# A change to a kernel

A Trainium2 kernel in raw Bass. Each change is traced through the code before it is run; then its result is given, and at the end why.

## The inputs

From the reference program:

~~~python
D_MODEL = 1024
BATCH = 1
SEQ = 256
DEPTH = 1
CHUNK = 64
Q_BLOCK = 128
SB_HEADS = 8
SB_HEAD_DIM = D_MODEL // SB_HEADS
SB_WIDTH = SB_HEADS * SB_HEAD_DIM
RET_HEADS = 4
RET_KEY_DIM = D_MODEL // RET_HEADS
RET_VAL_DIM = D_MODEL // RET_HEADS
RET_QK_WIDTH = RET_HEADS * RET_KEY_DIM
RET_WIDTH = RET_HEADS * RET_VAL_DIM
ROPE_BASE = 10000.0
EPS = 1e-6
SPLIT_SIZES = (SB_WIDTH, SB_WIDTH, SB_WIDTH, SB_WIDTH,
               RET_QK_WIDTH, RET_QK_WIDTH, RET_WIDTH, RET_WIDTH,
               D_MODEL, D_MODEL)
IN_COLS = sum(SPLIT_SIZES)
SPLIT_POINTS = tuple(int(v) for v in np.cumsum(SPLIT_SIZES)[:-1])
MLA_HEADS = 8
QK_NOPE = 64
QK_ROPE = 32
QK_HEAD = QK_NOPE + QK_ROPE
V_HEAD = 64
Q_LORA = 256
KV_LORA = 128
ROPE_THETA = 10000.0
RWKV_HEADS = 8
RWKV_HEAD = 64
RWKV_DIM = RWKV_HEADS * RWKV_HEAD
DECAY_LORA = 64
AAA_LORA = 64
GATE_LORA = 128
GN_EPS = 64e-5
PEER_HEADS = 8
N_KEYS = 128
N_EXPERTS = N_KEYS * N_KEYS
D_KEY = 256
HALF_KEY = D_KEY // 2
TOPK = 16
def setup_inputs(seed=0):
    out = dict(first_inputs(seed))
    for name, value in second_inputs(seed + 1).items():
        if name != "x":
            out[name + "_2"] = value
    return out
def setup_inputs(seed=0):
    import zlib
    import numpy as np
    out = dict(_drawn_inputs(seed))
    spreads = {}
    factors = {'b_merge': 8.0,
     'sb_q_gain': 8.0,
     'sb_k_gain': 8.0,
     'ret_out_gain': 3.529,
     'norm_mix_2': 5.083,
     'q_a_norm_2': 64.0,
     'w_uq_2': 17.644,
     'kv_a_norm_2': 64.0,
     'q_norm_2': 64.0,
     'k_norm_2': 64.0,
     'w_decay_up_2': 64.0,
     'w_aaa_up_2': 3.545,
     'aaa_base_2': 5.002,
     'k_k_2': 64.0,
     'k_a_2': 7.525,
     'r_k_2': 4.091,
     'ln_x_w_2': 64.0,
     'ln_x_b_2': 200.0,
     'norm_ffn_2': 39.168,
     'w_ukv_2': 5.022,
     'w_o_mla_2': 4.987,
     'decay_base_2': 8.0,
     'w_query_2': 8.0,
     'sub_keys1_2': 8.0,
     'sub_keys2_2': 8.0,
     'expert_down_2': 8.0,
     'expert_up_2': 8.0}
    for name, (base, spread) in spreads.items():
        noise = np.random.default_rng([zlib.crc32(name.encode()), seed]).standard_normal(out[name].shape)
        drawn = base * np.exp(spread * noise) if base else spread * noise
        out[name] = __import__('jax').numpy.asarray(drawn.astype(out[name].dtype))
    for name, factor in factors.items():
        out[name] = (out[name] * factor).astype(out[name].dtype)
    return out
~~~

## The kernel

This version passes the check below. Parts that the changes do not touch are left out, as marked.

~~~python
from contextlib import ExitStack
import numpy as np
import concourse.bass as bass
from concourse import mybir
from concourse.alu_op_type import AluOpType as ALU
F32 = mybir.dt.float32
I32 = mybir.dt.int32
U32 = mybir.dt.uint32
F32R = mybir.dt.float32r
ACT = mybir.ActivationFunctionType
AX = mybir.AxisListType.X
P = 128
S = 256
TT = S // P
D = 1024
KT = D // P
CW = 512
# ... lines 18 to 25 left out
N_KEYS, PEER_H, TOPK = 128, 8, 16
# ... lines 27 to 30 left out
HALF = [slice(0, 64), slice(64, 128)]
T01, T1 = slice(0, 2 * P), slice(2 * P, 3 * P)
def constants():
# ... lines 34 to 38 left out
    tok = np.arange(S, dtype=np.float32)[:, None]
    inv = np.float32(10000.0) ** (-np.arange(0, RET_D, 2, dtype=np.float32) / np.float32(RET_D))
    ang = (tok * inv[None, :]).astype(np.float32).astype(np.float64).reshape(TT, P, RET_D // 2)
    c["cos"] = np.cos(ang).transpose(1, 0, 2).reshape(P, -1)
    c["sin"] = np.sin(ang).transpose(1, 0, 2).reshape(P, -1)
    full = np.arange(S)
# ... lines 45 to 71 left out
    at, where = 0, {}
# ... lines 73 to 76 left out
class Banks:
    def __init__(self):
        self.used, self.at = [0] * 8, {}
    def use(self, key, b):
        assert key not in self.at, key
        self.at[key] = (b, self.used[b])
        self.used[b] += 1
        return self.at[key]
# ... lines 85 to 94 left out
def program(nc, ctx, I, out):
    pe, v, a, g, sp = nc.tensor, nc.vector, nc.scalar, nc.gpsimd, nc.sync
    def sem(name):
        return ctx.enter_context(nc.semaphore(name))
    psum = Banks()
    full = [sem(f"bank{b}_full") for b in range(8)]
    free = [sem(f"bank{b}_free") for b in range(8)]
# ... lines 102 to 108 left out
    squared, rooted, normed, h_biased = sem("squared"), sem("rooted"), sem("normed"), sem("h_biased")
# ... lines 110 to 155 left out
    bank = [ctx.enter_context(nc.psum_tensor(f"bank{b}", [P, CW], F32)).ap() for b in range(8)]
    def fill(key, b):
        b, n = psum.use(key, b)
        if n:
            pe.wait_ge(free[b], n)
        return bank[b]
    def filled(key):
        return full[psum.at[key][0]]
    def emptied(key):
        return free[psum.at[key][0]]
    def held(eng, key):
        b, n = psum.at[key]
        eng.wait_ge(full[b], n + 1)
        return bank[b]
    def clear(eng, key):
        b, n = psum.at[key]
        eng.wait_ge(free[b], n + 1)
    side_next, block_next = [0], [0]
    def side(key):
        side_next[0] += 1
        return fill(key, 4 + (side_next[0] - 1) % 4)
    ident = carve("ident", P)
    hT_at = cursor[0]
    hT = carve("hT", KT, S)
    hT_flat = hT.rearrange("p k n -> p (k n)")
    slot_at = cursor[0]
    slot = [carve(f"slot{j}", KT * CW) for j in range(2)]
    stat = carve("stat", 192)
    col = carve("col", 3)
    cT, cs = carve("cT", KT), carve("cs", KT)
    gain1 = carve("gain1", KT)
    modT = carve("modT", 8, KT)
# ... lines 188 to 194 left out
        at, n = where[name]
# ... lines 196 to 204 left out
    chunks += [(("out2", c), I["w_out_2"][0], c * CW, CW) for c in range(2)]
    chunks += [(("query", c), I["w_query_2"][0], c * CW, CW) for c in range(4)]
    chunk_at = {name: i for i, (name, *_) in enumerate(chunks)}
    chunk_end = {}
    def chunk_view(name):
        i = chunk_at[name]
        n, k = chunks[i][3], chunks[i][1].shape[0] // P
        return slot[i % 2][:, 0:k * n].rearrange("p (k n) -> p k n", k=k)
# ... lines 213 to 224 left out
    ada_w = [P1[:, j, M1:M2 + 1, :].rearrange("p g d -> p (g d)").rearrange("p (k n) -> p k n", k=KT) for j in range(2)]
# ... lines 226 to 241 left out
    oaT, obT = carve("oaT", KT, S), carve("obT", KT, S)
# ... lines 243 to 266 left out
    latT = carve("latT", 3, S)
# ... lines 268 to 279 left out
    omT = hT_flat[:, 0:4 * S].rearrange("p (k n) -> p k n", k=4)
# ... lines 281 to 292 left out
    arT = carve("arT", 4, 2, S)
    betaT, kappaT = carve("betaT", 4, S), carve("kappaT", 4, S)
    ldT, gdT = carve("ldT", 2, S), carve("gdT", S)
    WT = carve("WT", 4, S)
# ... lines 297 to 306 left out
    g_ = P2[:, :, MLA_IN + RD:MLA_IN + 2 * RD]
    NM = P2[:, :, MLA_IN + 2 * RD:MLA_IN + 3 * RD]
    rho = NM
    NMv = NM.rearrange("p t (h n) -> p t h n", h=RH)
    vh = v_.rearrange("p t (h n) -> p t h n", h=RH)
    cursor[0] = temps
    AT, BT, D1, D2, XI, YI, T1_ = (carve(n, TT, RH, RN) for n in ("AT", "BT", "D1", "D2", "XI", "YI", "T1_"))
    cursor[0] = temps
    ysq, yT, aside2 = carve("ysq", TT, RD), carve("yT", 4, S), carve("aside2", TT, D)
    merged2 = P2[:, :, GATES:GATES + D]
    odds = [range(q, RH, 2) for q in range(2)]
    ks, bonus, ys = stat[:, 64:80], stat[:, 80:96], stat[:, 96:112]
    ksv, ysv, bonus_h = (x.rearrange("p (t h) -> p t h", t=TT) for x in (ks, ys, bonus))
    def gate2(i, t, at):
        return P2[:, t, GATES + i * D + at.start:GATES + i * D + at.stop]
    def both(x):
        return x.unsqueeze(1).broadcast_to([P, TT, RD])
    def by_head(x):
        return x.rearrange("p t (h d) -> p t h d", h=RH)
    def each(x):
        return x.unsqueeze(3).broadcast_to([P, TT, RH, RN])
    def mask(x, n=RH):
        return x.unsqueeze(1).broadcast_to([P, n, RN])
    def chunk(t, cp):
        return slice((2 * t + cp) * RN, (2 * t + cp + 1) * RN)
    down_tile = [slot[0][:, j * D:(j + 1) * D] for j in range(3)]
    coeff = [slot[0][:, 3 * D + j * S:3 * D + (j + 1) * S] for j in range(4)]
    up_tile = [slot[1][:, j * D:(j + 1) * D] for j in range(4)]
    cursor[0] = slot_at + 4 * KT * CW
    up_low = [carve(f"up_low{j}", D) for j in range(4)]
    cursor[0] = hT_at
    hT_low = carve("hT_low", KT, S)
    cursor[0] = lasting_top
    dT_low, dT_high, up_hi = [], [], [None] * 4
    for j in range(3):
        dT_low.append(carve(f"dT_low{j}", KT, P))
        dT_high.append(carve(f"dT_high{j}", KT, P))
    hT_high = carve("hT_high", KT, S)
    A_high = [carve(f"A_high{j}", S) for j in range(4)]
    TH = TT * PEER_H
    gates, places = carve("gates", TH, TOPK), carve("places", TH, TOPK, dt=I32)
    gelu_at = cursor[0]
    G = carve("G", N_KEYS, S)
    cursor[0] = gelu_at
    A_low = [carve(f"A_low{n}", S) for n in range(N_KEYS)]
    for j, at in enumerate((4 * 4 * D, 5 * 4 * D, 0, 4 * D)):
        cursor[0] = lasting_top + at
        up_hi[j] = carve(f"up_high{j}", D)
    C_dram = nc.dram_tensor("c_dram", [N_KEYS * N_KEYS * S, 1], F32, kind="Internal").ap()
    turn_banks = ((4, 5), (0, 1), (2, 3))
    KEPT = 64
    HALVES, PAIRS = 4, 2
    cursor[0] = gelu_at + 4 * KEPT * S
    iota, tokens = carve("iota_keys", P), carve("tokens", TT)
    keys, keysT = carve("keys", 2, P), carve("keysT", 2, P)
    qT, sc = carve("qT", 2 * PEER_H, S), carve("sc", TH, 2, N_KEYS)
    peer_tmp = carve("peer_tmp", TT, D)
    s_now, s_rest = carve("s_now", HALVES, N_KEYS), carve("s_rest", HALVES, N_KEYS)
    best, which = carve("best", HALVES, TOPK), carve("which", HALVES, TOPK, dt=U32)
    cand, cand_rest = carve("cand", PAIRS, TOPK, TOPK), carve("cand_rest", PAIRS, TOPK * TOPK)
    best_sum, which_sum = carve("best_sum", PAIRS, TOPK), carve("which_sum", PAIRS, TOPK, dt=U32)
    TP = TT * PAIRS
    top_v, top_at = carve("top_v", TP, TOPK), carve("top_at", TP, TOPK, dt=U32)
    top_key = carve("top_key", TP, 2, TOPK, dt=U32)
    gate_norm = carve("gate_norm", TP)
    rank_u, rank = carve("rank_u", 2, TP, TOPK, dt=U32), carve("rank", 2, TP, TOPK)
    key_of, sel_key = carve("key_of", 2, TP, TOPK), carve("sel_key", 2, TP, TOPK)
    eq = [carve(f"eq{x}", TP, TOPK, TOPK) for x in range(2)]
    cursor[0] = gelu_at
    X_back, gt_back, scaled = carve("X_back", TT, D), carve("gt_back", D), carve("scaled", TT, D)
    def pe_turn(tag, tiles, size=4):
        for k in range(0, len(tiles), size):
            b = fill((tag, k // size), 4 + (k // size) % 4)
            for n in range(size):
                m = pe.transpose(b[:, n * P:(n + 1) * P], tiles[k + n], ident)
            m.then_inc(filled((tag, k // size)), 1)
    def pe_features(tag, tmp, base, t):
        pe.wait_ge(normed, base + t + 1)
        for k in range(0, KT, 4):
            b = fill((tag, t, k // 4), 4 + 2 * t + k // 4)
# ... lines 387 to 407 stand in the diff
            r = row_at[x]
            row = fill(("ada", r), 4 + r % 2)[0:1, :]
            pe.wait_ge(ada_summed, 2 * r + 2)
            pe.matmul(row, lhsT=col[:, 0:1], rhs=ada_acc[r % 2], start=True, stop=True).then_inc(filled(("ada", r)), 1)
    def pe_sb_turn(i, j):
        b = fill(("sbT", i, j), 4 + j)
        pe.wait_ge(sb_normed, 2 * i + j + 1)
        for qk in range(2):
            for t in range(TT):
                m = pe.transpose(b[:, (2 * qk + t) * P:(2 * qk + t + 1) * P], sb_n[j][:, t, qk, :], ident)
        m.then_inc(filled(("sbT", i, j)), 1)
    def pe_sb_score(i, j):
        z, q, k = fill(("sbz", i, j), 6 + j), sb_T[j][:, 0, :], sb_T[j][:, 1, :]
        clear(pe, ("sbT", i, j))
        pe.matmul(z[:, T01], lhsT=k[:, 0:P], rhs=q, start=True, stop=False, skip_group_check=True)
        pe.matmul(z[:, T1], lhsT=k[:, P:], rhs=q[:, P:], start=False, stop=False,
                  skip_group_check=True).then_inc(filled(("sbz", i, j)), 1)
    def pe_sb_keep(i, j):
        z = fill(("sbk", i, j), 6 + j)
        pe.matmul(z[:, T01], lhsT=negtri, rhs=sb_p[j][:, T01], start=False, stop=False, skip_group_check=True)
        pe.matmul(z[:, P:2 * P], lhsT=negones, rhs=sb_p[j][:, T1], start=False, stop=False, skip_group_check=True)
        pe.matmul(z[:, T1], lhsT=negtri, rhs=sb_p[j][:, T1], start=False, stop=True,
                  skip_group_check=True).then_inc(filled(("sbk", i, j)), 1)
    def pe_sb_weigh(i, j):
        o, w = fill(("sbo", i, j), 6 + j), sb_w[j]
        x = [P1[:, t, V_, (2 * i + j) * SB_D:(2 * i + j + 1) * SB_D] for t in range(TT)]
        pe.wait_ge(sb_weights, 2 * i + j + 1)
        pe.matmul(o[:, 0:P], lhsT=w[:, 0:P], rhs=x[0], start=True, stop=True)
        pe.matmul(o[:, P:2 * P], lhsT=w[:, P:2 * P], rhs=x[0], start=True, stop=False)
        pe.matmul(o[:, P:2 * P], lhsT=w[:, T1], rhs=x[1], start=False, stop=True).then_inc(filled(("sbo", i, j)), 1)
    def pe_ret_turn(i, j):
        pe.wait_ge(ret_rotated, 2 * i + j + 1)
        for qk in range(2):
            b = fill(("retT", i, j, qk), 4 + 2 * j + qk)
            for h in range(2):
                for t in range(TT):
                    m = pe.transpose(b[:, (2 * h + t) * P:(2 * h + t + 1) * P], ret_n[j][:, t, qk, h, :], ident)
            m.then_inc(filled(("retT", i, j, qk)), 1)
    def pe_ret_score(i, j):
        z, q, k = fill(("retz", i, j), 4 + 2 * j), ret_T[j][:, 0], ret_T[j][:, 1]
        clear(pe, ("retT", i, j, 1))
        for h in range(2):
            pe.matmul(z[:, T01], lhsT=k[:, h, 0:P], rhs=q[:, h, :], start=(h == 0), stop=False, skip_group_check=True)
            m = pe.matmul(z[:, T1], lhsT=k[:, h, P:], rhs=q[:, h, P:], start=False, stop=(h == 1), skip_group_check=True)
        m.then_inc(filled(("retz", i, j)), 1)
    def pe_ret_weigh(i, j):
        o, w = fill(("reto", i, j), 5 + 2 * j), ret_w[j]
        x = [P1[:, t, RV, (2 * i + j) * RET_D:(2 * i + j + 1) * RET_D] for t in range(TT)]
        clear(pe, ("retz", i, j))
        pe.matmul(o[:, 0:RET_D], lhsT=w[:, 0:P], rhs=x[0], start=True, stop=True)
        pe.matmul(o[:, RET_D:], lhsT=w[:, P:2 * P], rhs=x[0], start=True, stop=False)
        pe.matmul(o[:, RET_D:], lhsT=w[:, T1], rhs=x[1], start=False, stop=True).then_inc(filled(("reto", i, j)), 1)
    def pe_first_block():
        pe.wait_ge(start_in, 48)
        for t in range(TT):
            pe_features("h1", P1[:, :, Q_, :], 0, t)
        for t in range(TT):
            for k in range(2):
                clear(pe, ("h1", t, k))
        pe.wait_ge(constants_set, 3)
        for x in range(40):
            for i in range(4):
                step = {1: pe_sb_turn, 2: pe_sb_score, 4: pe_sb_keep, 5: pe_sb_weigh}.get(x - SB[i])
                if step == pe_sb_turn and i == 0:
                    pe.wait_ge(first_in, 16 * 9)
                if step:
                    step(i, 0)
                    step(i, 1)
            for i in range(2):
                step = {2: pe_ret_turn, 3: pe_ret_score, 4: pe_ret_weigh}.get(x - RET[i])
                if step:
                    step(i, 0)
                    step(i, 1)
            if x == 39:
                for j in range(2):
                    clear(pe, ("sbo", 3, j))
                pe_turn("oaT", tiles_of(P1[:, :, G_, :]))
            pe_block(("in", x // 2), hT, x % 2)
            pe_ada_row(x)
    def pe_merge():
        b = side(("modT",))
# ... lines 489 to 492 left out
        for c in range(2):
            for t in range(TT):
                pe_block(("sb", c), oaT, t)
# ... lines 496 to 499 left out
        for c in range(2):
            for t in range(TT):
                pe_block(("ret", c), obT, t)
# ... lines 503 to 506 left out
        pe_block(("out", 0), hT, 0)
        pe_block(("out", 1), hT, 0)
        pe_block(("out", 0), hT, 1)
        pe_features("h2", P2[:, :, 0:D], 2, 0)
        pe_block(("out", 1), hT, 1)
    def pe_mla_turn(i, j):
        b = fill(("mlaT", i, j), 4 + j)
# ... lines 514 to 518 left out
    def pe_mla_score(i, j):
        z, T = fill(("mlaz", i, j), 4 + j), mla_T[j][0:QH].rearrange("p a n -> p (a n)")
# ... lines 521 to 523 left out
    def pe_mla_keys(i, j):
        b = fill(("mlak", i, j), 4 + j)
# ... lines 526 to 529 left out
    def pe_mla_weigh(i, j):
        o, w = fill(("mlao", i, j), 4 + j), mla_s[j]
# ... lines 532 to 535 left out
    def pe_mla():
        pe.wait_ge(h_biased, 2)
        pe_block(("mla",), hT, 0)
        pe_block(("rw", 0), hT, 0)
        pe_features("h2", P2[:, :, 0:D], 2, 1)
        pe.wait_ge(h_biased, 4)
        pe_block(("mla",), hT, 1)
        pe_block(("rw", 0), hT, 1)
        pe.wait_ge(lat_normed, 4)
        pe_turn("latT", tiles_of(lat), size=3)
        for t in range(TT):
            pe_block(("rw", 1), hT, t)
# ... lines 548 to 551 left out
        for half in range(2):
            for t in range(TT):
                pe_sums(("uq", half, t), latT, w_uq[:, :, half * n:(half + 1) * n], t)
        for half in range(2):
            for t in range(TT):
                pe_sums(("ukv", half, t), latT[:, 2:3, :], w_ukv[:, :, half * CW:(half + 1) * CW], t)
        for j in (2, 3):
            for t in range(TT):
                pe_block(("rw", j), hT, t)
        for i in range(2):
            for q, step in enumerate((None, pe_mla_turn, pe_mla_score, pe_mla_keys)):
# ... lines 563 to 565 left out
                pe_block(("gate", 2 * i + q // 2), hT, q % 2)
# ... lines 567 to 571 left out
    def pe_rwkv():
        for j, n in ((3, 256), (1, CW), (0, CW), (2, CW)):
            for t in range(TT):
                clear(pe, ("rw", j, 0, t))
                b = side(("shift", j, t))
                at = slice(MLA_IN + j * CW, MLA_IN + j * CW + n)
# ... lines 578 to 582 left out
        for t in range(TT):
            b, x = side(("ldT", t)), RW[:, t, 3 * RD:]
# ... lines 585 to 588 left out
        for w in range(2):
            for t in range(TT):
                if w == 0:
                    clear(pe, ("ldT", t))
                tok = slice(t * P, (t + 1) * P)
                pe.matmul(side(("low", t, w)), lhsT=ldT[0:65, w, tok], rhs=lora[0:65, w, :], start=True,
                          stop=True).then_inc(filled(("low", t, w)), 1)
        for t in range(TT):
            clear(pe, ("low", t, 0))
            pe.matmul(side(("upto", t)), lhsT=upto, rhs=sg[:, t, :], start=True,
                      stop=True).then_inc(filled(("upto", t)), 1)
            pe.matmul(side(("below", t)), lhsT=below, rhs=sg[:, t, :], start=True,
                      stop=True).then_inc(filled(("below", t)), 1)
        b = side(("gend",))
# ... lines 603 to 607 left out
        for t in range(TT):
            pe.matmul(side(("gateup", t)), lhsT=gdT[:, t * P:(t + 1) * P], rhs=w_gate, start=True,
# ... lines 610 to 615 left out
        for t in range(TT):
# ... lines 617 to 619 left out
            for q in range(2):
                b = fill(("xi", t, q), 4 + 2 * t + q)
# ... lines 622 to 630 left out
    def pe_pairs(tag, src, t, banks):
        for q in range(2):
            b = fill((tag, t, q), banks[q])
# ... lines 634 to 639 left out
    def pe_invert():
        for i in range(5):
            for t in range(TT):
                b = fill(("n", i, t), 4 + t)
# ... lines 644 to 654 left out
            for t in range(TT):
                bx, by = fill(("x", i, t), t) if i < 4 else None, fill(("y", i, t), 2 + t)
                clear(pe, ("n", i, t))
                for h in range(RH):
                    for rows in HALF:
                        at = slice(h * RN, (h + 1) * RN)
# ... lines 661 to 668 left out
    def pe_states():
        side_next[0] = 0
        for t in range(TT):
            b = side(("bv", t))
            for h in range(RH):
                for rows in HALF:
                    m = pe.matmul(b[rows, h * RN:(h + 1) * RN], lhsT=BT[rows, t, h, :], rhs=vh[rows, t, h, :],
                                  start=True, stop=True)
            m.then_inc(filled(("bv", t)), 1)
            for cp in range(2):
                b = side(("w", t, cp))
                for h in range(RH):
                    m = pe.matmul(b[HALF[h % 2], h // 2 * RN:(h // 2 + 1) * RN],
                                  lhsT=alpha[HALF[cp], t, h * RN:(h + 1) * RN], rhs=YI[HALF[cp], t, h, :],
                                  start=True, stop=True)
                m.then_inc(filled(("w", t, cp)), 1)
            b = side(("u0", t))
            clear(pe, ("bv", t))
            for h in range(RH):
                for rows in HALF:
                    m = pe.matmul(b[rows, h * RN:(h + 1) * RN], lhsT=YI[rows, t, h, :], rhs=T1_[rows, t, h, :],
                                  start=True, stop=True)
            m.then_inc(filled(("u0", t)), 1)
        for t in range(TT):
            for cp in range(2):
                clear(pe, ("w", t, cp))
        for c in range(4):
            t, rows = c // 2, HALF[c % 2]
            for q in range(2):
                b = side(("ws", c, q))
                pe.wait_ge(state_ready, c + 1)
                for h in odds[q]:
                    m = pe.matmul(b[rows, h // 2 * RN:(h // 2 + 1) * RN], lhsT=WT[HALF[q], h // 2, chunk(t, c % 2)],
                                  rhs=states[HALF[q], c, h // 2, :], start=True, stop=True)
                m.then_inc(filled(("ws", c, q)), 1)
            if c == 3:
                break
            b = side(("s", c))
            for q in range(2):
                clear(pe, ("ws", c, q))
            for h in range(RH):
                o = b[HALF[h % 2], h // 2 * RN:(h // 2 + 1) * RN]
                at = slice(h * RN, (h + 1) * RN)
                pe.matmul(o, lhsT=kappa[rows, t, at], rhs=v_[rows, t, at], start=True, stop=False)
                m = pe.matmul(o, lhsT=beta[rows, t, at], rhs=U[rows, t, at], start=False, stop=True)
            m.then_inc(filled(("s", c)), 1)
        for q in range(2):
            clear(pe, ("ws", 3, q))
        for t in range(TT):
            b = side(("yd", t))
            for h in range(RH):
                for rows in HALF:
                    at = slice(h * RN, (h + 1) * RN)
                    pe.matmul(b[rows, at], lhsT=D1[rows, t, h, :], rhs=U[rows, t, at], start=True, stop=False)
                    m = pe.matmul(b[rows, at], lhsT=D2[rows, t, h, :], rhs=v_[rows, t, at], start=False, stop=True)
            m.then_inc(filled(("yd", t)), 1)
            for q in range(2):
                b = side(("ys", t, q))
                for h in odds[q]:
                    for cp in range(2):
                        m = pe.matmul(b[HALF[cp], h // 2 * RN:(h // 2 + 1) * RN],
                                      lhsT=arT[HALF[q], h // 2, 1, chunk(t, cp)],
                                      rhs=states[HALF[q], 2 * t + cp, h // 2, :], start=True, stop=True)
                m.then_inc(filled(("ys", t, q)), 1)
    def pe_mix():
        for k in range(2):
            clear(pe, ("omT", k))
        for part in range(2):
            for t in range(TT):
                pe_block(("o_mla",), omT, t, part, 2)
        pe.wait_ge(y_done, 1)
        pe_turn("yT", tiles_of(y))
        for k in range(2):
            clear(pe, ("yT", k))
        for part in range(2):
            for t in range(TT):
                pe_block(("o_rwkv",), yT, t, part, 2)
        pe.wait_ge(merged_half, 8)
        pe_turn("m2T", tiles_of(merged2))
        for k in range(4):
            clear(pe, ("m2T", k))
# ... lines 750 to 791 stand in the diff
        pe.matmul(o, lhsT=lhs_high.bitcast(F32R), rhs=rhs.bitcast(F32R), start=False, stop=False,
                  skip_group_check=True)
        return pe.matmul(o, lhsT=lhs.bitcast(F32R), rhs=rhs_high.bitcast(F32R), start=False, stop=stop,
                         skip_group_check=True)
    def pe_tile_turn(n):
        pe.wait_ge(down_in[n % 3], 16 * (n // 3 + 1))
        for k4 in range(2):
            b = fill(("turn", n, k4), turn_banks[n % 3][k4])
            for k in range(4):
                m = pe.transpose(b[:, k * P:(k + 1) * P], down_tile[n % 3][:, (4 * k4 + k) * P:(4 * k4 + k + 1) * P], ident)
            m.then_inc(filled(("turn", n, k4)), 1)
    def pe_tile_down(n):
        b = fill(("down", n), 6 + n % 2)[:, 0:S]
        clear(pe, ("turn", n, 0))
        clear(pe, ("turn", n, 1))
        for k in range(KT):
            m = pe_three(b, dT_low[n % 3][:, k, :], dT_high[n % 3][:, k, :], hT_low[:, k, :], hT_high[:, k, :],
                         k == 0, k == KT - 1)
        m.then_inc(filled(("down", n)), 1)
    def pe_tile_up(p):
        pe.wait_ge(weighed, p + 1)
        pe.wait_ge(up_split, p + 1)
        for t in range(TT):
            for half in range(2):
                at = slice(half * CW, (half + 1) * CW)
                m = pe_three(bank[2 * t + half], A_low[p][:, t * P:(t + 1) * P], A_high[p % 4][:, t * P:(t + 1) * P],
                             up_low[p % 4][:, at], up_hi[p % 4][:, at], p == 0, p == N_KEYS - 1)
        m.then_inc(tile_done, 1)
    def pe_experts():
        pe.wait_ge(h_low_ready, 1)
        pe_tile_turn(0)
        pe_tile_turn(1)
        for n in range(N_KEYS):
            if n + 2 < N_KEYS:
                pe_tile_turn(n + 2)
            pe_tile_down(n)
        for b in range(4):
            fill(("acc", b), b)
        for p in range(N_KEYS):
            pe_tile_up(p)
    pe_first_block()
    pe_merge()
    pe_mla()
    pe_rwkv()
    pe_invert()
    pe_states()
    pe_mix()
    pe_query()
    pe_experts()
    def v_turn(tag, dst, n, size=4):
        for k in range(0, n, 2):
            b = held(v, (tag, k))
            v.tensor_copy(dst(k * size, size), b[:, 0:size * P].rearrange("p (k n) -> p k n", k=size)
                          ).then_inc(emptied((tag, k)), 1)
    def by_tile(dst, n):
        return lambda k, c: dst[:, k % n:k % n + c, (k // n) * P:(k // n + 1) * P]
    def v_rstd(dst, sums, count):
        v.wait_ge(count[0], count[1])
        v_own.settle(v.reciprocal(dst, sums))
    def v_norm(tmp, base, t):
        r = stat[:, 2 + t:3 + t]
        v_rstd(r, r, (rooted, base + t + 1))
        v.tensor_scalar(tmp[:, t, :], X[:, t, :], r, None, ALU.mult).then_inc(normed, 1)
    def v_features(tag, gain, bias, t):
        for k in range(2):
            key, to = (tag, t, k), hT[:, 4 * k:4 * k + 4, t * P:(t + 1) * P]
            b = held(v, key).rearrange("p (k n) -> p k n", k=4)
            v.tensor_tensor(to, b, over_tokens(gain, 4 * k, 4), ALU.mult).then_inc(emptied(key), 1)
            if bias is not None:
                clear(v, key)
                v.tensor_tensor(to, to, over_tokens(bias, 4 * k, 4), ALU.add).then_inc(h_biased, 1)
    def v_take(key, dst):
        b = held(v, key)
        v.tensor_copy(dst, b[:, 0:dst.shape[1]]).then_inc(emptied(key), 1)
    def v_ada_sum(x):
        if x in ada_at:
            p = ada_at[x]
            r = p // 2
            acc, w = ada_acc[r % 2][:, p % 2 * AW:(p % 2 + 1) * AW], ada_w[p % 2]
            v.wait_ge(ada_in[p % 2], 16 * (r + 1))
# ... lines 872 to 874 left out
            for k in range(1, KT):
                m = v.scalar_tensor_tensor(acc, w[:, k, :], cs[:, k:k + 1], acc, ALU.mult, ALU.add)
                if k < KT - 1:
# ... lines 878 to 907 left out
    def v_sb_score(i, j):
        z = bank[6 + j]
# ... lines 910 to 939 left out
    def v_first_block():
# ... lines 941 to 950 left out
        for x in range(40):
# ... lines 952 to 980 left out
            if x == 39:
                v_turn("oaT", by_tile(oaT, KT), 4)
# ... lines 983 to 985 left out
    def v_gated(name, part, t, gate, to, merged, aside, count):
        at = slice(part * CW, (part + 1) * CW)
        key = name
        if t == 0:
            b = held(v, key)
            m = v.tensor_tensor(to[:, t, at], b, gate(t, at), ALU.mult)
            m.then_inc(emptied(key), 1)
            clear(v, key)
        else:
            clear(v, key)
            m = v.tensor_tensor(to[:, t, at], aside[:, t, at], gate(t, at), ALU.mult)
            if merged is not None:
                v_own.settle(m)
        if merged is not None:
            v.tensor_tensor(merged[:, t, at], merged[:, t, at], aside[:, t, at], ALU.add).then_inc(merged_half, 1)
        elif t == 1:
            m.then_inc(count, 1)
    def v_merge():
# ... lines 1004 to 1030 left out
        v_turn("obT", by_tile(obT, KT), 4)
# ... lines 1032 to 1034 left out
        v_turn("mT", by_tile(hT, KT), 4)
        for c in range(2):
            at = slice(c * CW, (c + 1) * CW)
# ... lines 1038 to 1105 left out
    def v_mla_score(i, j):
# ... lines 1107 to 1109 left out
        for t, at in enumerate((slice(0, P), slice(P, 3 * P))):
# ... lines 1111 to 1122 left out
    def v_mla():
# ... lines 1124 to 1133 left out
        for half in range(2):
            v_take(("uq", half, 0), Qm[:, 0, half * n:(half + 1) * n])
        for half in range(2):
            v_take(("ukv", half, 0), KVm[:, 0, half * CW:(half + 1) * CW])
        for half in range(2):
            clear(v, ("uq", half, 1))
            clear(v, ("ukv", half, 1))
# ... lines 1141 to 1149 left out
        for dst, src, f, x, n, at in ((qh, Qv, 0, q_gain[:, 0:NOPE], NOPE, 0), (qh, Qv, 1, q_gain[:, NOPE:], ROPE, NOPE),
                                      (kh, KVv, 2, k_gain[:, 0:NOPE], NOPE, 0)):
# ... lines 1152 to 1287 left out
    def v_mix():
# ... lines 1289 to 1302 left out
        for part in range(2):
            for t in range(TT):
                v_gated(("o_mla", part, t), part, t, lambda t, at: gate2(0, t, at), merged2, None, aside2, aside_free)
        for part in range(2):
            for t in range(TT):
                v_gated(("o_rwkv", part, t), part, t, lambda t, at: gate2(1, t, at), aside2, merged2, aside2, None)
        v_turn("m2T", by_tile(hT, KT), 4)
        for c in range(2):
            at = slice(c * CW, (c + 1) * CW)
            b = held(v, ("out2", c, 0, 0))
            v.tensor_tensor(aside2[:, 0, at], b, gt[:, at], ALU.mult).then_inc(emptied(("out2", c, 0, 0)), 1)
            clear(v, ("out2", c, 0, 0))
            v.tensor_tensor(X[:, 0, at], X[:, 0, at], aside2[:, 0, at], ALU.add).then_inc(x_half, 1)
        v_norm(peer_tmp, 4, 0)
        for c in range(2):
            at = slice(c * CW, (c + 1) * CW)
            if c:
                v_features("h3", modT[:, 7, :], modT[:, 3, :], 0)
            clear(v, ("out2", c, 0, 1))
# ... lines 1322 to 1328 left out
    def v_query():
        v_norm(peer_tmp, 4, 1)
        v_features("h3", modT[:, 7, :], modT[:, 3, :], 1)
        b = held(v, ("keysT",))
        v.tensor_copy(keysT, b[:, 0:2 * P].rearrange("p (k n) -> p k n", k=2)).then_inc(emptied(("keysT",)), 1)
        v.wait_ge(h_biased, 8)
        v_high(hT_high, hT).then_inc(h_high_ready, 1)
# ... lines 1336 to 1349 left out
    def v_top(c, t, part):
        sums = cand.rearrange("p o a b -> p o (a b)")
        if part == 0:
            clear(v, ("score", c, t))
# ... lines 1354 to 1356 left out
        elif part == 1:
            v_set_aside(range(HALVES), s_now, best, which, s_rest)
        elif part == 2:
            v_eight(range(HALVES), s_rest, best, 8)
            v_places(range(HALVES), best, which, s_rest)
        elif part == 3:
# ... lines 1363 to 1365 left out
            v_eight(range(PAIRS), sums, best_sum, 0)
            v_set_aside(range(PAIRS), sums, best_sum, which_sum, cand_rest)
        else:
            v_eight(range(PAIRS), cand_rest, best_sum, 8)
            v_places(range(PAIRS), best_sum, which_sum, cand_rest)
            rows = slice(PAIRS * t, PAIRS * (t + 1))
# ... lines 1372 to 1379 left out
    def v_picks(c, part):
        g4 = gates[:, TP * c:TP * (c + 1), :]
        if part == 0:
# ... lines 1383 to 1389 left out
        elif part == 1:
            v_match(0)
            v_keys(0)
        elif part == 2:
            v.tensor_reduce(sel_key[:, 0], eq[0], AX, ALU.add)
            v_match(1)
        elif part == 3:
            v_keys(1)
            v_own.settle(v.tensor_reduce(sel_key[:, 1], eq[1], AX, ALU.add))
        else:
            v_own.settle(v.scalar_tensor_tensor(rank[:, 0], sel_key[:, 0], float(N_KEYS), sel_key[:, 1], ALU.mult, ALU.add))
            for t in range(TT):
                rows = slice(PAIRS * t, PAIRS * (t + 1))
                v.tensor_scalar(places[:, TP * c + PAIRS * t:TP * c + PAIRS * (t + 1), :], rank[:, 0, rows, :], float(S),
# ... lines 1404 to 1408 left out
    def v_tile_turn(n):
        for k4 in range(2):
            key, at = ("turn", n, k4), slice(4 * k4, 4 * k4 + 4)
            b = held(v, key).rearrange("p (k n) -> p k n", k=4)
            v.wait_ge(down_high, 2 * n + k4 + 1)
            v_low(dT_low[n % 3][:, at, :], b, dT_high[n % 3][:, at, :]).then_inc(emptied(key), 1)
    def v_choose():
        for t in range(TT):
            for part in range(5):
                v_top(0, t, part)
        for part in range(5):
            v_picks(0, part)
        held(v, ("query", 3, 0, 1))
        v_low(hT_low, hT, hT_high).then_inc(h_low_ready, 1)
        for c in range(1, 4):
            for t in range(TT):
                for part in range(5):
                    v_top(c, t, part)
                    v_tile_turn(15 * (c - 1) + 5 * t + part)
            for part in range(5):
                v_picks(c, part)
                v_tile_turn(15 * (c - 1) + 10 + part)
# ... lines 1431 to 1443 left out
    def v_experts():
# ... lines 1445 to 1456 left out
        for t in range(TT):
            for half in range(2):
                at = slice(half * CW, (half + 1) * CW)
                v_own.settle(v.tensor_tensor(scaled[:, t, at], bank[2 * t + half], gt_back[:, at], ALU.mult))
# ... lines 1461 to 1473 left out
    def a_take(key, dst):
        b = held(a, key)
        a.copy(dst, b[:, 0:dst.shape[1]]).then_inc(emptied(key), 1)
# ... lines 1477 to 1481 left out
    def a_root(dst, sums, n, eps_col, count):
        a.activation(dst, sums, ACT.Sqrt, bias=col[:, eps_col:eps_col + 1], scale=1.0 / n).then_inc(count, 1)
# ... lines 1484 to 1535 left out
    def a_first_block():
# ... lines 1537 to 1543 left out
        for x in range(40):
# ... lines 1545 to 1575 left out
            if x == 39:
                a_turn("oaT", by_tile(oaT, KT), 4)
# ... lines 1578 to 1581 left out
    def a_merge():
# ... lines 1583 to 1592 left out
        a_turn("obT", by_tile(obT, KT), 4)
# ... lines 1594 to 1596 left out
        a_turn("mT", by_tile(hT, KT), 4)
# ... lines 1598 to 1635 left out
    def a_mla_score(i, j):
        for t, at in enumerate((slice(0, P), slice(P, 3 * P))):
# ... lines 1638 to 1644 left out
    def a_mla():
# ... lines 1646 to 1657 left out
        for half in range(2):
            a_take(("uq", half, 1), Qm[:, 1, half * n:(half + 1) * n])
        for half in range(2):
            a_take(("ukv", half, 1), KVm[:, 1, half * CW:(half + 1) * CW])
        for half in range(2):
            for t in range(TT):
                clear(a, ("uq", half, t))
                clear(a, ("ukv", half, t))
# ... lines 1666 to 1724 left out
    def a_mix():
# ... lines 1726 to 1730 left out
        for part in range(2):
            a_take(("o_mla", part, 1), aside2[:, 1, part * CW:(part + 1) * CW])
        for part in range(2):
            a.wait_ge(aside_free, 2 + part + 1)
            a_take(("o_rwkv", part, 1), aside2[:, 1, part * CW:(part + 1) * CW])
        a_turn("m2T", by_tile(hT, KT), 4)
        a.wait_ge(x_half, 2)
        a_squares(peer_tmp, 4, 0)
        for c in range(2):
            a_take(("out2", c, 0, 1), aside2[:, 1, c * CW:(c + 1) * CW])
    def a_query():
        a.wait_ge(x_added, 4)
        a_squares(peer_tmp, 4, 1)
# ... lines 1744 to 1748 left out
        for c in range(4):
            for t in range(2):
                b = held(a, ("query", c, 0, t))
                a.copy(qT[:, 4 * c + 2 * t:4 * c + 2 * t + 2, :], b.rearrange("p (a n) -> p a n", a=2)
                       ).then_inc(emptied(("query", c, 0, t)), 1)
            for t in range(TT):
                b = held(a, ("score", c, t))
                a.copy(sc[:, 4 * c + 2 * t:4 * c + 2 * t + 2], b.rearrange("p (h a n) -> p h a n", h=2, a=2)
                       ).then_inc(emptied(("score", c, t)), 1)
# ... lines 1758 to 1763 left out
    def a_tile_turn(n):
        if n > 2:
            held(a, ("down", n - 3))
        for k4 in range(2):
            key, at = ("turn", n, k4), slice(4 * k4, 4 * k4 + 4)
            b = held(a, key).rearrange("p (k n) -> p k n", k=4)
            a.copy(dT_high[n % 3][:, at, :].bitcast(F32R), b).then_inc(down_high, 1)
    def a_tile_gelu(n):
        b = held(a, ("down", n))[:, 0:S]
# ... lines 1773 to 1859 left out
    def s_chunks():
        for i, (name, w, c0, n) in enumerate(chunks):
            if i > 1:
# ... lines 1863 to 1865 left out
                held(sp, chunk_end[chunks[i - 2][0]])
            sp.dma_start(chunk_view(name), w[:, c0:c0 + n].rearrange("(k p) n -> p k n", p=P)).then_inc(chunk_in[i % 2], 16)
# ... lines 1868 to 1870 left out
            if name == ("o_rwkv",):
                sp.wait_ge(zeros_set, 1)
                sp.dma_start(C_dram.rearrange("(p a b) o -> p a (b o)", p=P, b=CW),
                             zeros.unsqueeze(1).broadcast_to([P, N_KEYS * S // CW, CW])).then_inc(zeroed, 16)
# ... lines 1875 to 1882 left out
    def s_coeff(p):
        if p > 3:
            sp.wait_ge(gated, p - 3)
        sp.dma_start(coeff[p % 4], C_dram[p * P * S:(p + 1) * P * S].rearrange("(e n) o -> e (n o)", n=S)
                     ).then_inc(coeff_in[p % 4], 16)
    def s_experts():
        held(sp, ("query", 3, 0, 0))
        held(sp, ("query", 3, 0, 1))
# ... lines 1891 to 1907 left out
        for t in range(TT):
            for half in range(2):
                at = slice(half * CW, (half + 1) * CW)
                sp.wait_ge(scaled_ready, 2 * t + half + 1)
# ... lines 1912 to 1916 left out
def kernel(**inputs):
# ... lines 1918 to 1929 left out
    I["x_dram"] = nc.dram_tensor("x_dram", [S, D], F32, kind="Internal").ap()
    I["mod_dram"] = nc.dram_tensor("mod_dram", [1, 6 * D], F32, kind="Internal").ap()
    out = nc.dram_tensor("out_dram", [1, S, D], F32, kind="ExternalOutput").ap()
    build(nc, I, out)
    return run_bass_kernel_spmd(nc, [arrays], core_ids=[0]).results[0]["out_dram"]
~~~

## The check

Each version is built for the chip and then run in the instruction-level simulator with its race detector on. The run must end, and the outputs must be finite and agree with the reference within bounds. A version can fail by a data race, a semaphore race, a deadlock, NaN or inf, wrong values, a read of memory that it has not written, or a refusal by the build. The simulator fills memory that was never written with NaN and refuses most reads of bytes that still belong to an earlier tile.

## Change 1, to the kernel above

~~~diff
--- before.py
+++ after.py
@@ -387,21 +387,23 @@
             for n in range(4):
                 m = pe.transpose(b[:, n * P:(n + 1) * P], tmp[:, t, (k + n) * P:(k + n + 1) * P], ident)
             m.then_inc(filled((tag, t, k // 4)), 1)
-    def pe_sums(key, lhs, w, t):
+    def pe_sums(key, lhs, w, t, aside=None):
         b = block_next[0]
         block_next[0] = (b + 1) % 4
         sums = fill(key, b)[:, 0:w.shape[2]]
         for k in range(w.shape[1]):
+            if aside and k == 6:
+                aside()
             m = pe.matmul(sums, lhsT=lhs[:, k, t * P:(t + 1) * P], rhs=w[:, k, :],
                           start=(k == 0), stop=(k == w.shape[1] - 1))
         m.then_inc(filled(key), 1)
-    def pe_block(name, lhs, t, part=0, parts=1):
+    def pe_block(name, lhs, t, part=0, parts=1, aside=None):
         i = chunk_at[name]
         if t == 0 and part == 0:
             pe.wait_ge(chunk_in[i % 2], 16 * (i // 2 + 1))
         w = chunk_view(name)
         n = w.shape[2] // parts
-        pe_sums((*name, part, t), lhs, w[:, :, part * n:(part + 1) * n], t)
+        pe_sums((*name, part, t), lhs, w[:, :, part * n:(part + 1) * n], t, aside)
         chunk_end[name] = (*name, part, t)
     def pe_ada_row(x):
         if x in row_at:
@@ -750,42 +752,56 @@
         pe_block(("out2", 0), hT, 0)
         pe_block(("out2", 1), hT, 0)
         pe_block(("out2", 0), hT, 1)
-        pe_features("h3", peer_tmp, 4, 0)
-        pe_block(("out2", 1), hT, 1)
+        pe_block(("out2", 1), hT, 1, aside=lambda: pe_features("h3", peer_tmp, 4, 0))
     def pe_query():
-        pe_features("h3", peer_tmp, 4, 1)
-        b = fill(("keysT",), 4)
+        b = fill(("keysT",), 6)
         pe.wait_ge(peer_in, 64)
         for k in range(2):
             m = pe.transpose(b[:, k * P:(k + 1) * P], keys[:, k, :], ident)
         m.then_inc(filled(("keysT",)), 1)
+        pe.wait_ge(h_biased, 6)
+        for c in range(2):
+            pe_query_half(c, 0)
+        pe_features("h3", peer_tmp, 4, 1)
         pe.wait_ge(h_biased, 8)
-        for c in range(4):
-            name = ("query", c)
-            w = chunk_view(name)
+        for c in range(2):
+            pe_query_half(c, 1)
+        clear(pe, ("keysT",))
+        for c in range(2):
+            pe_score(c)
+        for c in (2, 3):
+            pe_query_half(c, None)
+            pe_score(c)
+    def pe_query_half(c, half):
+        name = ("query", c)
+        w = chunk_view(name)
+        tok = slice(0, S) if half is None else slice(half * P, (half + 1) * P)
+        if half != 1:
             pe.wait_ge(chunk_in[chunk_at[name] % 2], 16 * (chunk_at[name] // 2 + 1))
-            for t in range(2):
+        for t in range(2):
+            if half != 1:
                 b = block_next[0]
                 block_next[0] = (b + 1) % 4
-                sums = fill((*name, 0, t), b).rearrange("p (a n) -> p a n", a=2)
+                fill((*name, 0, t), b)
+            sums = bank[psum.at[(*name, 0, t)][0]].rearrange("p (a n) -> p a n", a=2)
+            for k2 in range(2):
+                for k in range(KT):
+                    m = pe.matmul(sums[:, k2, tok], lhsT=w[:, k, (2 * t + k2) * P:(2 * t + k2 + 1) * P], rhs=hT[:, k, tok],
+                                  start=(k == 0), stop=(k == KT - 1))
+            if half != 0:
+                m.then_inc(filled((*name, 0, t)), 1)
+        chunk_end[name] = (*name, 0, 1)
+    def pe_score(c):
+        for t in range(2):
+            clear(pe, ("query", c, 0, t))
+        for t in range(TT):
+            b = side(("score", c, t))
+            o = b.rearrange("p (h a n) -> p h a n", h=2, a=2)
+            for h in range(2):
                 for k2 in range(2):
-                    for k in range(KT):
-                        m = pe.matmul(sums[:, k2, :], lhsT=w[:, k, (2 * t + k2) * P:(2 * t + k2 + 1) * P], rhs=hT[:, k, :],
-                                      start=(k == 0), stop=(k == KT - 1))
-                m.then_inc(filled((*name, 0, t)), 1)
-            chunk_end[name] = (*name, 0, 1)
-            for t in range(2):
-                clear(pe, (*name, 0, t))
-            if c == 0:
-                clear(pe, ("keysT",))
-            for t in range(TT):
-                b = side(("score", c, t))
-                o = b.rearrange("p (h a n) -> p h a n", h=2, a=2)
-                for h in range(2):
-                    for k2 in range(2):
-                        m = pe.matmul(o[:, h, k2, :], lhsT=qT[:, 4 * c + 2 * h + k2, t * P:(t + 1) * P],
-                                      rhs=keysT[:, k2, :], start=True, stop=True)
-                m.then_inc(filled(("score", c, t)), 1)
+                    m = pe.matmul(o[:, h, k2, :], lhsT=qT[:, 4 * c + 2 * h + k2, t * P:(t + 1) * P],
+                                  rhs=keysT[:, k2, :], start=True, stop=True)
+            m.then_inc(filled(("score", c, t)), 1)
     def pe_three(o, lhs, lhs_high, rhs, rhs_high, start, stop):
         pe.matmul(o, lhsT=lhs_high.bitcast(F32R), rhs=rhs_high.bitcast(F32R), start=start, stop=False,
                   skip_group_check=True)
~~~

### Trace

1. Hunks in order.
- `pe_sums` and `pe_block` gain `aside`, a callable run before the matmul with `k == 6`; the group's bank is one of 0..3.
- `pe_mix`: `pe_features("h3", peer_tmp, 4, 0)` (banks 4 and 5, waits `normed`) moves inside the group of `("out2", 1)` with t = 1.
- `pe_query`: the `keysT` transposes move from after the h3 t = 1 features to before them, and from bank 4 to bank 6. A wait on `h_biased` 6 is added. Query chunks 0 and 1 are split into token halves around the h3 t = 1 features.
- New `pe_query_half` (banks 0..3, `hT`, `chunk_in`, `full`) and `pe_score` (`side`, banks 4..7, `qT`, `keysT`).
- No hunk touches the vector, scalar or sync programs.

2. Is a transpose inside an open out2 group harmful? The group sits in a bank from `block_next`, 0..3. `pe_features` fills `4 + 2 * t + k // 4`, which is 4 and 5 for t = 0. By the Trainium skill's PSUM page, a first matmul's clearing of written-bits covers only the bank holding its output, in the quadrants written, so the open sum keeps its bits. `out2` has D = 1024 rows, so k = 0..7 and k = 6 is reached once.

3. Can that aside wait for its own group? `pe.wait_ge(normed, base + t + 1)` asks for 5. `v_norm(peer_tmp, 4, 0)` follows the loop over `("out2", c, 0, 0)`, whose groups were issued earlier. The scalar side waits `x_half` 2, made in that same loop, then runs `a_squares(peer_tmp, 4, 0)`. Nothing printed there needs `("out2", 1, 0, 1)`. On the vector queue, c = 0 first waits for `("out2", 0, 0, 1)` to be cleared; that group is complete and the scalar engine takes it. Then `v_features("h3", ..., 0)` drains banks 4 and 5, so this part proceeds.

4. `hT` under the aside: `v_features` for t = 0 writes columns 0..127. The matmuls k = 6 and 7 still to run have t = 1 and read columns 128..255. The t = 0 reads of both out2 chunks precede the transposes on the tensor queue, and the tensor engine page has matmuls start and complete in program order. The columns are disjoint for the remainder.

5. Split query groups: half 0 writes `sums[:, 0, 0:128]` and `sums[:, 1, 0:128]`; half 1 writes the columns 128..255 of each. Each of the four groups in a bank runs k = 0..7 to its stop before the next starts, so a later `start` clears bits but no data, and no unfinished sum is hit. `fill` is called only when `half != 1`, so the key is used once; `filled` is incremented only when `half != 0`. For chunks 0 and 1, four keys take the four block banks in turn. The scalar copy waits for the full increment, after half 1. The h3 t = 0 bias adds bring `h_biased` to 6 (2 and 4 are the h2 levels that `pe_mla` waits for, two increments per t), matching the new wait before half 0.

6. Now `keysT` in bank 6. `fill(("keysT",), 6)` gives it some turn n of bank 6: `psum.at = (6, n)`, and `used[6]` becomes n + 1. The last earlier holder of bank 6 among the printed lines is `("m2T", 2)`, drained by `v_turn`. `pe.wait_ge(free[6], n)` can therefore be met. The two transposes run after `peer_in` 64 and `full[6]` rises to n + 1. The lines that feed `peer_in` are left out, so this step assumes it arrives.

7. The next user of bank 6 on the tensor queue: `pe_query_half` for c = 0, 1 uses banks 0..3 only. Then `pe_features("h3", peer_tmp, 4, 1)` calls `b = fill((tag, t, k // 4), 4 + 2 * t + k // 4)`, with t = 1, k = 0: bank 6, turn n + 1. `fill` issues `pe.wait_ge(free[b], n)` with the value n + 1. So the tensor queue stops until `keysT` has been emptied. Who empties it, and when?

8. The only printed emptying of `keysT` is in `v_query`:
`v_norm(peer_tmp, 4, 1)`
`v_features("h3", modT[:, 7, :], modT[:, 3, :], 1)`
`b = held(v, ("keysT",))` and then `v.tensor_copy(keysT, ...).then_inc(emptied(("keysT",)), 1)`.
The vector queue reaches `v_features` first. Its first trip, k = 0, has key `("h3", 1, 0)` and calls `held(v, key)`, which is `eng.wait_ge(full[6], (n + 1) + 1)`, that is n + 2. `full[6]` stands at n + 1 after the `keysT` transposes. The increment to n + 2 is the `then_inc` on the last h3 t = 1 transpose into bank 6, which lies behind the tensor wait of step 7.

9. Could either wait be met otherwise? `free[6]` rises once per use, and turn n belongs to `keysT`; its increment sits behind the vector wait. ScalarE might in principle copy `keysT` in the left-out part of `a_query`, but the printed vector copy is the one that writes the `keysT` buffer and counts the bank empty. In the earlier arrangement `keysT` was filled after the h3 features, in bank 4 whose h3 t = 0 contents had already been drained, which agrees with the vector order; the change reverses the tensor order alone. Engine queues are in order, ScalarE and VectorE being strict FIFO by the PSUM page, so the vector copy cannot overtake the blocked feature instruction.

10. The cycle is: tensor waits `free[6] >= n + 1`, supplied by the vector copy of `keysT`; the vector engine waits `full[6] >= n + 2`, supplied by the tensor transposes of h3 t = 1. The `normed` 6 wait before it can be met, since `v_norm` precedes `v_features`, so the tensor queue does reach the bank wait.

11. Remaining places: `pe_score` clears `keysT` and both query keys before reading, and takes banks through `side` with `fill` waits; it lies beyond the cycle. Its operands are those of the removed code.

12. Weighing: steps 2 to 5 give no earlier fault. The cycle of steps 7 to 10 depends on no timing and occurs on every schedule. The forecast is a deadlock over bank 6 between the tensor and vector engines.

Verdict before the run: it deadlocks (chance of passing: 3 in 100).

### Result

The version deadlocked.

~~~text
DeadlockException: Deadlock detected!
simulate(): machine quiescent with 58 timeline(s) still parked — deadlock:
  core 0 I-11104: parked on SemWait { wait: SyncWait { sync_type: semaphore, id: 106, ant_name: Some("bank6_full"), wait_mode: sem_ge_imm, wait_value: Some(46), wait_reg: None }, receive_overhead_ns: 7 }
  core 0 I-13914: parked on SemWait { wait: SyncWait { sync_type: semaphore, id: 102, ant_name: Some("bank2_full"), wait_mode: sem_ge_imm, wait_value: Some(29), wait_reg: None }, receive_overhead_ns: 8 }
[cut]
~~~

## Trying a fix

Steps 7 to 10 found this: "bank6_full" 46 is the vector wait for `("h3", 1, 0)`, n + 2 with n = 44; the tensor wait for 45 on `free[6]` is not shown. Restoring `keysT` to bank 4 removes the cycle and keeps the new tensor order.

~~~diff
--- before.py
+++ after.py
@@ -755,5 +755,5 @@
         pe_block(("out2", 1), hT, 1, aside=lambda: pe_features("h3", peer_tmp, 4, 0))
     def pe_query():
-        b = fill(("keysT",), 6)
+        b = fill(("keysT",), 4)
         pe.wait_ge(peer_in, 64)
         for k in range(2):
~~~

Bank 4 is emptied by the t = 0 features, which the tensor queue awaits anyway through `h_biased` 6. The t = 1 features use banks 6 and 7, so the vector engine can drain them before copying `keysT`; `pe_score` reuses bank 4 only after `clear(pe, ("keysT",))`. The remaining risk is the earlier wait for `peer_in` 64, whose loads are left out, or a race in the split query groups that the deadlock hid. Both look unlikely. Chance of passing: 90 in 100.

The patched version passed the check.

The pass confirms that bank 4 breaks the cycle, that `peer_in` 64 arrives at its new place, and that the split query groups hold; the patched version was not run on a chip. The patch cures the fault and keeps the new tensor order. The `keysT` transposes wait until the vector engine has emptied `("h3", 0, 0)` from bank 4.

## Why change 1 failed

The rule is the code's own full and free counting: a bank's next fill waits for its last use to be emptied, so the emptying must not stand behind a wait for that next fill. VectorE's strict FIFO, from the PSUM page, makes the order binding. Before the change, `keysT` came after the features and in another bank than theirs for t = 1. A chip, following the same semaphores, would hang too (not run).

The trace in hindsight. The forecast was right. Steps 7, 8 and 9 decided it: the tensor wait on bank 6's free count, the vector wait on its full count, and no other printed supplier for either.

Step 11 misplaces one wait: `pe_score` clears only the two query keys, while `clear(pe, ("keysT",))` stands in `pe_query` before the first `pe_score(c)`. The forecast does not rest on this.

Steps 3 and 6 rested partly on left-out scalar lines, and step 9 allowed for the left-out part of `a_query`. The failing run's message does not settle the doubt in step 6 about `peer_in`. The patched version does: it differs only in the bank, waits for the same 64 at the same place, and ends.

To carry over. When a PSUM fill is moved ahead of another on the tensor queue, check whether both use the same bank, and whether the queue that empties the first must pass a wait for the second before it gets there.
